# A change to a kernel

A Trainium2 kernel in raw Bass. Each change is traced through the code before it is run; then its result is given, and at the end why.

## The inputs

From the reference program:

~~~python
D_MODEL = 1024
BATCH = 1
SEQ = 256
DEPTH = 4
CHUNK = 64
N_MIXERS = 3
EPS = 1e-6
N_FOX = (DEPTH + 2) // 3
N_S5 = (DEPTH + 1) // 3
N_POOL = DEPTH // 3
FOX_HEADS = 16
FOX_HEAD_DIM = D_MODEL // FOX_HEADS
Q_BLOCK = 128
FOX_IN = 3 * D_MODEL + FOX_HEADS
FORGET_BIAS_CENTER = 3.0
S5_GROUP = 16
S5_GROUPS = D_MODEL // S5_GROUP
S5_STATE = 64
S5_DT_MIN = 1e-3
S5_DT_MAX = 1e-1
POOL_WINDOWS = (2, 4, 8, 16)
POOL_GROUPS = len(POOL_WINDOWS)
POOL_WIDTH = D_MODEL // POOL_GROUPS
D_FF = -(-8 * D_MODEL // (3 * 256)) * 256
F32 = jnp.float32
DEPTH_2 = 2
ROPE_BASE = 10000.0
LN_EPS = 1e-5
NEG = -1e30
RET_HEADS = 4
RET_DIM = 64
RET_W = RET_HEADS * RET_DIM
MLA_HEADS = 8
MLA_NOPE = 64
MLA_ROPE = 32
MLA_V = 64
MLA_Q_RANK = 256
MLA_KV_RANK = 128
MLA_W = MLA_HEADS * MLA_V
MLSTM_HEADS = 4
MLSTM_DIM = 64
MLSTM_W = MLSTM_HEADS * MLSTM_DIM
MLSTM_CONV = 4
MIX_W = RET_W + MLA_W + MLSTM_W
D_IN = sum(IN_SIZES)
D_FF_2 = 2816
N_EXPERTS = 8
TOP_K = 2
D_FF_EXPERT = 3584
def setup_inputs(seed=0):
    out = dict(first_inputs(seed))
    for name, value in second_inputs(seed + 1).items():
        if name != "x":
            out[name + "_2"] = value
    return out
def setup_inputs(seed=0):
    import zlib
    import numpy as np
    out = dict(_drawn_inputs(seed))
    spreads = {}
    factors = {'s5_a_re': 62.792,
     'pool_b': 7.781,
     'ret_gn_w_2': 28.514,
     'mla_q_norm_w_2': 8.0,
     'mla_kv_norm_w_2': 8.0,
     'mlstm_conv_b_2': 8.0,
     'mlstm_b_i_2': 8.0,
     'mlstm_gn_w_2': 8.0,
     'ln1_w_2': 3.332,
     'ln1_b_2': 3.355,
     'ln2_w_2': 3.801,
     'ln2_b_2': 3.406}
    for name, (base, spread) in spreads.items():
        noise = np.random.default_rng([zlib.crc32(name.encode()), seed]).standard_normal(out[name].shape)
        drawn = base * np.exp(spread * noise) if base else spread * noise
        out[name] = jnp.asarray(drawn.astype(out[name].dtype))
    for name, factor in factors.items():
        out[name] = (out[name] * factor).astype(out[name].dtype)
    return out
~~~

## The kernel

This version passes the check below. Parts that the changes do not touch are left out, as marked.

~~~python
from contextlib import ExitStack
import numpy as np
import concourse.bass as bass
from concourse import mybir
P = 128
S = 256
TT = S // P
D = 1024
KD = D // P
DEPTH1 = 4
N_HEADS = 16
HD = 64
# ... lines 13 to 15 left out
G5, C5, P5 = 64, 16, 64
GPT = P // C5
# ... lines 18 to 26 left out
RING = 3
PROB_X = 23552
SLOT = 6144
FC = 256
NSUB = FC // P
CAP = 96
NCK, CK = 32, 8
ARENA = 26384
LATE_AT = 17408
HALVES = (slice(0, 64), slice(64, 128))
# ... lines 37 to 45 left out
def constant_table():
# ... lines 47 to 54 left out
    up = np.where(q >= k, 0.0, NEG)
# ... lines 56 to 88 left out
    half = np.where(np.arange(P) < 64, -1.0, 1.0)[:, None]
# ... lines 90 to 127 left out
    def up(self, name, n=1):
        self.count[name] = self.count.get(name, 0) + n
        return self.value(name)
# ... lines 131 to 133 left out
        reg, adds, before, rounds = self.loops.pop()
# ... lines 135 to 146 left out
def build(nc, inp, table, out):
# ... lines 148 to 150 left out
    with ctx:
        def sb(name, shape, dt=F32):
            return ctx.enter_context(nc.sbuf_tensor(name, shape, dt))
        def sem(name):
            return ctx.enter_context(nc.semaphore(name))
        ring = sb("ring", [P, RING, SLOT])
# ... lines 157 to 159 left out
        const = sb("const", [P, n_early])
        vec = sb("vec", [P, P])
        vec_rows = sb("vec_rows", [P, P])
        arena = sb("arena", [P, ARENA])
# ... lines 164 to 167 left out
        ps = ctx.enter_context(nc.psum_tensor("ps", [P, 8, 512], F32))
        def cst(name, p=P, lo=0, n=None):
            a, width = const_at[name]
            if a >= n_early:
                a += LATE_AT - n_early
                return arena[0:p, a + lo:a + (width if n is None else lo + n)]
            return const[0:p, a + lo:a + (width if n is None else lo + n)]
        ident = cst("ident")
# ... lines 176 to 207 left out
        wT = cv(8, GPT, P)
        v_g = cv(8, GPT, CK, C5)
        k_all = cv(8, CK, C5)
        uT = cv(8, S)
        b_zip = cv(C5 + G5 * 2 * C5)
# ... lines 213 to 216 left out
        bb = b_zip[:, C5:].rearrange("p (g c) -> p g c", c=2 * C5)[:, :, 0:C5]
        bb_turn = k_all.rearrange("p a b c -> p (a b) c")
        c_T = uT.rearrange("p a b -> p (a b)").rearrange("p (a k n) -> p a k n", a=2, k=8)
        b_own = arena[:, 14592:15616].rearrange("p (g c) -> p g c", c=C5)
        b_other = arena[:, 15616:16640].rearrange("p (g c) -> p g c", c=C5)
# ... lines 222 to 225 left out
        d_own = arena[:, 1664:1792].rearrange("p (k c) -> p k c", c=C5)
        turn_n = arena[:, 0:2048].rearrange("p (g n) -> p g n", n=NCK)
        whole_n = arena[:, 2048:4096].rearrange("p (g n) -> p g n", n=NCK)
        mag_n = whole_n
        part_a = arena[:, 0:1024].rearrange("p (a n) -> p a n", a=2)
        part_b = arena[:, 1024:2048].rearrange("p (a n) -> p a n", a=2)
        cos_n, sin_n, z_n = (ring[:, i, 4096:6144].rearrange("p (k n) -> p k n", k=4) for i in range(3))
# ... lines 233 to 242 stand in the diff
        row_tmp = cv(2, D)
        rowv = arena[:, 15360:17408].rearrange("p (a n) -> p a n", a=2)
        r_qk = arena[:, 0:1024].rearrange("p (a n) -> p a n", a=4)
# ... lines 246 to 283 left out
        def expert_slot(n):
            return ring[:, n, :] if n < RING else last_slot
# ... lines 286 to 293 left out
        full_dve = sem("psum_full_for_dve")
# ... lines 295 to 297 left out
        dve_to_act = sem("dve_result_for_act")
        dve_to_pe = sem("dve_result_for_pe")
        act_step = sem("act_step_done")
        dve_step = sem("dve_step_done")
# ... lines 302 to 305 left out
        act_to_pe = sem("act_result_for_pe")
        s5_loaded = sem("s5_parameters_loaded")
        c_ready = sem("s5_output_rows_ready")
        turned_ready = sem("s5_input_maps_ready")
        turned_full = sem("s5_input_maps_turned")
# ... lines 311 to 317 stand in the diff
        ex_loaded = [sem(f"expert_gate_up_loaded{i}") for i in range(RING + 1)]
        ex_down_loaded = [sem(f"expert_down_loaded{i}") for i in range(RING + 1)]
        ex_released = [sem(f"expert_gate_up_released{i}") for i in range(RING + 1)]
# ... lines 321 to 338 left out
        def _(sp):
            t = Tally()
            use = [0]
            sp.dma_start(x[:, :, :], inp["x"][0].rearrange("(t p) d -> p t d", p=P)).then_inc(x_loaded, 16)
            sp.dma_start(const[:, :], table[:, 0:n_early]).then_inc(const_loaded, 16)
            def slot_free():
                slot = use[0] % RING
                use[0] += 1
                if use[0] > RING:
                    sp.wait_ge(released[slot], t.up(f"released{slot}"))
                return slot
            def piece(w, c0, n, kt=KD):
                slot = slot_free()
                dst = ring[:, slot, 0:kt * n].rearrange("p (k n) -> p k n", n=n)
                src = w.rearrange("(k p) n -> p k n", p=P)[:, :, c0:c0 + n]
                cuts = [0, (kt + 2) // 3, (2 * kt + 2) // 3, kt] if kt > 2 else None
                if cuts:
                    for a, b in zip(cuts, cuts[1:]):
                        sp.dma_start(dst[:, a:b], src[:, a:b]).then_inc(loaded[slot], 16)
                else:
                    third = n // 4
                    for a, b in ((0, third), (third, 2 * third), (2 * third, n)):
                        sp.dma_start(dst[:, :, a:b], src[:, :, a:b]).then_inc(loaded[slot], 16)
            def chunk(gate, up, down, f0):
                slot = slot_free()
                for i, w in enumerate((gate, up)):
                    sp.dma_start(ring[:, slot, i * 2048:(i + 1) * 2048].rearrange("p (k n) -> p k n", n=FC),
                                 w.rearrange("(k p) n -> p k n", p=P)[:, :, bass.ds(f0, FC)]).then_inc(loaded[slot], 16)
                sp.dma_start(ring[:, slot, 4096:6144].rearrange("p (s n) -> p s n", n=D),
# ... lines 368 to 372 left out
            def fox(j):
# ... lines 374 to 376 left out
                for c0 in (0, 512, 1024, 1536):
                    piece(w, c0, 512)
                for c0 in (0, 512):
                    piece(inp["fox_w_out"][j], c0, 512)
# ... lines 381 to 386 stand in the diff
                piece(inp["pool_w"][0].rearrange("g c d -> (g c) d"), 0, S)
            fox(0)
            ffn(("a", 0))
# ... lines 390 to 395 left out
            def hybrid(l):
                w = inp["w_in_2"][l]
                for c0, n in ((0, 512), (512, 512), (1440, 512), (1952, 520), (1024, 416)):
                    piece(w, c0, n)
                piece(inp["mla_w_uq_2"][l], 0, 768, kt=2)
                piece(inp["mla_w_ukv_2"][l], 0, D, kt=1)
                for c0 in (0, 512):
                    piece(inp["w_out_2"][l], c0, 512)
# ... lines 404 to 406 left out
            def expert_chunk(gate, up, down, f0, first):
                n = t.up("expert_chunk") - 1
                slot = n % M_RING
                if first and slot < RING:
                    sp.wait_ge(released[slot], t.count[f"released{slot}"] + 1)
                elif first:
                    sp.wait_ge(x_ready, 13)
                else:
                    sp.wait_ge(ex_released[slot], t.up(f"ex_released{slot}"))
                at = expert_slot(slot)
                for i, w in enumerate((gate, up)):
                    sp.dma_start(at[:, i * 2048:(i + 1) * 2048].rearrange("p (k n) -> p k n", n=FC),
                                 w.rearrange("(k p) n -> p k n", p=P)[:, :, bass.ds(f0, FC)]).then_inc(ex_loaded[slot], 16)
                if not first:
                    sp.wait_ge(ex_down_released[slot], t.up(f"ex_down_released{slot}"))
                sp.dma_start(at[:, 4096:6144].rearrange("p (s n) -> p s n", n=D),
                             down[bass.ds(f0, FC), :].rearrange("(s p) n -> p s n", p=P)).then_inc(ex_down_loaded[slot], 16)
            def moe_pass(b):
                for e in range(N_EXP):
# ... lines 426 to 434 left out
                    with sp.Fori(0, M_ROUNDS - done) as i:
# ... lines 436 to 443 left out
            sp.wait_ge(overflow_ready, 1)
            more = sp.value_load(overflow[0:1, 0:1], min_val=0, max_val=1)
            with sp.If(more > 0):
                for b in range(1, PASSES):
                    moe_pass(b)
            sp.wait_ge(out_stored, 16)
        @block.scalar
        def _(act):
# ... lines 452 to 467 left out
            def drain(ins):
                ins.then_inc(drained_act, 1)
                return t.up("drained_act")
            def full():
                act.wait_ge(full_act, t.up("full_act"))
# ... lines 473 to 479 left out
            def xT_banks(g, for_dve=False):
                for j in (0, 2):
                    full()
                    for kk in range(2):
                        k = 2 * j + kk
                        ins = act.activation(xT[:, k, :], ps[:, j, kk * S:(kk + 1) * S], ACT.Copy,
# ... lines 486 to 499 left out
            def s5_maps(c):
                if c == 0:
                    act.wait_ge(s5_loaded, S5_LOADS)
                    act.activation(dt5, dt5, ACT.Exp).then_inc(act_to_dve, 1)
                    act.wait_ge(dve_to_act, t.up("dve_to_act"))
# ... lines 505 to 507 left out
                if c >= 3:
                    T = c - 3
                    act.wait_ge(turned_full, T + 1)
                    b = 2 * ((c - 1) % 2)
                    act.activation(wT[:, T, :, :].rearrange("p (b j) n -> p b (j n)", b=2), ps[:, b:b + 2, :], ACT.Copy)\
                       .then_inc(turned_kept, 1)
            def fox(j):
# ... lines 515 to 521 left out
                for i in range(4):
                    full()
                    drain(act.activation(qT[:, 2 * i:2 * i + 2, :],
                                         ps[:, (5 + i) % 8, :].rearrange("p (a b) -> p a b", b=S), ACT.Copy,
                                         scale=HD ** -0.5))
                attend(8)
            def attend(pairs):
                for i in range(pairs + 2):
                    if i >= 2:
                        full()
                        drain(act.activation(probT[:, i % 2, :, :], ps[:, 4:6, 0:3 * P], ACT.Copy))
                    if i < pairs:
                        act.wait_ge(dve_to_act, t.up("dve_to_act"))
# ... lines 535 to 540 left out
            def s5():
                rms_xT(3, VEC_AT["mix_norm_g"] + KD)
                act.wait_ge(dve_to_act, t.up("dve_to_act"))
                turns = turn_n.rearrange("p (k g) n -> p k (g n)", k=4)
                act.activation(sin_n, turns, ACT.Sin, scale=cst("turn_scale"))
                then(act.activation(cos_n, turns, ACT.Sin, scale=TWO_PI / 2))
                then(act.activation(cos_n, cos_n, ACT.Square))
# ... lines 548 to 555 stand in the diff
                                         ACT.Copy))
                def swap(p):
                    full()
                    act.activation(turned_s[0:64, p, :], ps[64:P, 4 + p, :], ACT.Copy)
                    act.activation(turned_s[64:P, p, :], ps[0:64, 4 + p, :], ACT.Copy).then_inc(act_to_dve, 1)
                def other_half(p):
                    act.wait_ge(dve_to_act, t.up("dve_to_act"))
                    act.activation(part_b[0:64, p % 2, :], z_n[64:P, p, :], ACT.Copy)
                    act.activation(part_b[64:P, p % 2, :], z_n[0:64, p, :], ACT.Copy).then_inc(act_to_dve, 1)
# ... lines 565 to 589 stand in the diff
                        act.activation(glu[:, 2 * c + i, :], ps[:, 4 * c + 2 + i, :], ACT.Sigmoid).then_inc(act_to_dve, 1)
            rms_xT(1, VEC_AT["mix_norm_g"])
            fox(0)
            rms_xT(2, VEC_AT["ffn_norm_g"])
# ... lines 594 to 610 left out
            def ln():
                act.wait_ge(dve_to_act, t.up("dve_to_act"))
                act.activation(small[:, 4:6], small[:, 44:46], ACT.Sqrt, bias=eps2).then_inc(act_to_dve, 1)
            def hybrid(l):
                xT_banks(None)
                full()
                drain(act.activation(r_qk, ps[:, 4:6, :].rearrange("p b (a n) -> p (b a) n", a=2), ACT.Copy))
                for i in range(TT):
                    full()
                    act.activation(r_v[:, i, :], ps[:, 6 + i, 0:S], ACT.Copy)
                    drain(act.activation(r_g[:, i, :], ps[:, 6 + i, S:2 * S], ACT.Silu))
                for i in range(TT):
                    full()
                    act.activation(m_v[:, i, :, 0:HD], ps[:, 4 + i, 0:S].rearrange("p (h n) -> p h n", n=HD), ACT.Copy)
# ... lines 625 to 632 left out
                act.wait_ge(dve_to_act, t.up("dve_to_act"))
                act.activation(m_qk, m_qk, ACT.Silu).then_inc(act_to_pe, 1)
                full()
                drain(act.activation(vec_ml[:, 0:8], ps[:, 5, 0:8], ACT.Exp))
                for p in range(2):
                    act.wait_ge(dve_to_act, t.up("dve_to_act"))
                    act.activation(probT[:, p], probT[:, p], ACT.Exp).then_inc(act_to_dve, 1)
                for i in range(TT):
                    full()
                    ins = act.activation(c_rows[:, i, :], ps[:, i, 0:384], ACT.Copy)
                    act.wait_ge(drained_act, drain(ins))
                full()
                drain(act.activation(kr_T[64:96, :], ps[64:96, 2, 0:S], ACT.Copy))
# ... lines 646 to 652 left out
                for c in range(3):
                    src = ps[:, 6 + c // 2, (c % 2) * S:(c % 2 + 1) * S]
                    wv = v_col("mla_q_norm_w_2", 2 * l + c) if c < 2 else v_col("mla_kv_norm_w_2", l)
                    ins = act.activation(cT[:, c, :], src, ACT.Copy, scale=wv)
                drain(ins)
                act.wait_ge(dve_to_act, t.up("dve_to_act"))
                act.activation(vec_ml[:, 32:48], vec_ml[:, 32:48], ACT.Sqrt, scale=1.0 / HD, bias=eps2).then_inc(act_to_dve, 1)
                for n, b in enumerate((0, 1, 2, 4)):
                    full()
                    drain(act.activation(q_mla[0:96, 2 * n:2 * n + 2, :], ps[0:96, b, :].rearrange("p (a n) -> p a n", a=2),
                                         ACT.Copy, scale=MLA_SCALE))
                full()
                for c in range(4):
                    name, dst = ("ret_gn_w_2", c) if c < 2 else ("mlstm_gn_w_2", 4 + c)
                    ins = act.activation(mixT[:, dst, :], ps[:, 5 + c // 2, (c % 2) * S:(c % 2 + 1) * S], ACT.Copy,
                                         scale=v_col(name, 2 * l + c % 2))
                drain(ins)
                for n in range(4):
                    full()
                    drain(act.activation(k_mla[0:HD, 2 * n:2 * n + 2, :],
                                         ps[0:HD, (0, 1, 2, 4)[n], :].rearrange("p (a n) -> p a n", a=2), ACT.Copy))
# ... lines 674 to 683 left out
            def moe_pass():
                def xe_copy(e):
                    full()
                    drain(act.activation(xe_two[:, e % 2].rearrange("p (b a) n -> p b (a n)", b=2), ps[:, 6:8, 0:4 * CAP],
                                         ACT.Copy))
                def y_rows_copy():
                    full()
                    drain(act.activation(y_e[0:CAP, :].rearrange("p (b n) -> p b n", b=2), ps[0:CAP, 2:4, :], ACT.Copy))
# ... lines 692 to 697 left out
                for e in range(N_EXP):
# ... lines 699 to 710 left out
                    drain(act.activation(yT_e.rearrange("p (b a) n -> p b (a n)", b=2), ps[:, 4:6, 0:4 * CAP], ACT.Copy))
                y_rows_copy()
            xT_banks(None)
            act.wait_ge(dve_to_act, t.up("dve_to_act"))
# ... lines 715 to 756 left out
        def _(pe):
            t = Tally()
            use = [0]
            holder = {}
# ... lines 761 to 765 left out
            def claim(*banks):
                for b in banks:
                    if b in holder:
                        pe.wait_ge(*holder.pop(b))
            def to_act(ins, *banks):
                ins.then_inc(full_act, 1)
                tk = (drained_act, t.up("drained_act"))
                for b in banks:
                    holder[b] = tk
                return tk
            def to_dve(ins, *banks):
                ins.then_inc(full_dve, 1)
                tk = (drained_dve, t.up("drained_dve"))
                for b in banks:
                    holder[b] = tk
                return tk
# ... lines 782 to 788 left out
            def to_x(ins, *banks):
                ins.then_inc(full_dve, 1)
                tk = (x_ready, t.up("x_ready"))
# ... lines 792 to 809 left out
            def turn(src, for_dve=False):
                tks = []
# ... lines 812 to 826 left out
            def xT_ready(tks):
                for tk in tks[2:]:
                    pe.wait_ge(*tk)
            def rms_xT(for_dve=False):
                pe.wait_ge(dve_to_pe, t.up("dve_to_pe"))
                tks = turn(xn, for_dve)
# ... lines 833 to 874 left out
            def mix_out(plain=True):
                for c in range(2):
                    slot, w = wslot(512)
                    for i in range(TT):
# ... lines 879 to 883 left out
                        else:
                            to_dve(ins, b)
                    release(slot)
            def fox(j):
                slot, w = wslot(528)
                claim(0)
                to_act(feats(ps[0:16, 0, 0:S], w, 512, 16, xT), 0)
                for i in range(TT):
                    claim(1 + i)
                    ins = rows(ps[:, 1 + i, :], xT, i, w, 0, 512)
                    to_dve(ins, 1 + i)
                release(slot)
                slot, w = wslot(512)
                for i in range(TT):
                    claim(3 + i)
                    ins = rows(ps[:, 3 + i, :], xT, i, w, 0, 512)
                    to_dve(ins, 3 + i)
                release(slot)
                b = 5
                for to in (to_act, to_dve):
                    for c in range(2):
                        slot, w = wslot(512)
                        for m in range(4):
# ... lines 907 to 909 left out
                            if m % 2 == 1:
                                tk = to(ins, b % 8)
                                b += 1
                        release(slot)
                        if to is to_act:
                            q_tk = tk
                pe.wait_ge(*q_tk)
                pe.wait_ge(*tk)
                pe.wait_ge(dve_to_pe, t.up("dve_to_pe"))
                def scores(i, o, q0, n):
# ... lines 920 to 922 left out
                    for r in range(2):
                        pr, h = slice(HD * r, HD * r + HD), 2 * i + r
                        ins = pe.matmul(o[:, r], lhsT=ident[pr, HD * r + h:HD * r + h + 1].to_broadcast([HD, P]),
# ... lines 926 to 930 left out
            def s5_inputs(i):
                if i == 8:
                    pe.wait_ge(c_ready, 1)
                    claim(0, 1, 2, 3)
                    for a in range(2):
                        for k in range(8):
                            ins = pe.transpose(ps[:, 2 * a + k // 4, (k % 4) * P:(k % 4 + 1) * P], c_in[:, a, k, :], ident)
                    to_dve(ins, 0, 1, 2, 3)
                if i == 9:
                    claim(4)
                    for a in range(2):
                        ins = pe.transpose(ps[:, 4, a * G5:(a + 1) * G5], lam_in[0:G5, a, :], ident[0:G5, 0:G5])
                    to_dve(ins, 4)
            def s5_maps(c):
                b = 2 * ((c - 1) % 2)
                if 3 <= c < N_CH:
                    T = c - 3
                    pe.wait_ge(turned_ready, T + 1)
                    for j in range(GPT):
                        ins = pe.transpose(ps[:, b + j // 4, (j % 4) * P:(j % 4 + 1) * P], wT[:, T, j, :], ident)
                    ins.then_inc(turned_full, 1)
                if c == N_CH:
                    pe.wait_ge(maps_ready, 1)
                    for T in range(8):
                        for half in range(2):
                            for q in range(4):
                                j = 2 * q + half
                                g = T * GPT + j
                                a = 2 * C5 * g + (0 if half else C5)
                                ins = pe.matmul(ps[32 * q:32 * q + 32, b + T // 4, (T % 4) * P:(T % 4 + 1) * P],
                                                lhsT=b_zip[:, a:a + 2 * C5],
                                                rhs=v_g[:, T, j, :, :].rearrange("p t c -> p (t c)"),
                                                start=(half == 0), stop=(half == 1))
                    ins.then_inc(kernel_full, 1)
            def s5():
                rms_xT()
                for c in range(2):
                    slot, w = wslot(512)
                    for m in range(4):
# ... lines 970 to 972 left out
                        ins = feats(ps[:, b, (m % 2) * S:(m % 2 + 1) * S], w, m * P, P, xT)
                        if m % 2 == 1:
                            tk = to_act(ins, b)
# ... lines 976 to 982 stand in the diff
                        for q in range(4):
# ... lines 984 to 990 stand in the diff
                        tk = (to_act, to_dve)[j // 2 % 2](ins, j // 2)
                        if j == 5:
                            act_tk = tk
                pe.wait_ge(*act_tk)
                pe.wait_ge(*tk)
                for T in range(8):
                    p = T // 2
                    if T % 2 == 0:
# ... lines 999 to 1021 stand in the diff
                    for j in range(GPT):
                        for q in range(4):
                            T = 4 * i + q
                            k, c0 = T // 2, (T % 2) * S + j * NCK
                            ins = pe.matmul(ps[32 * q:32 * q + 32, 4 + 2 * i + j // 4, (j % 4) * P:(j % 4 + 1) * P],
# ... lines 1027 to 1047 stand in the diff
                        slot, w = wslot(512)
                        for i in range(TT):
                            b = 4 * c + 2 * half + i
                            claim(b)
                            ins = rows(ps[:, b, :], gT, i, w, 0, 512)
                            if half:
                                ins.then_inc(full_act, 1)
                                holder[b] = (x_ready, t.value("x_ready") + 1)
                            else:
                                to_dve(ins, b)
                        release(slot)
                t.up("x_ready")
            def pool():
                pe.wait_ge(dve_to_pe, t.up("dve_to_pe"))
                slot, w = wslot(S)
                for i in range(TT):
                    for c in range(2):
# ... lines 1065 to 1069 left out
                        to_dve(ins, 2 * i + c)
                release(slot)
                t.up("x_ready")
            def attend(pairs, scores, v_of, beside=None):
                pt = {}
                for i in range(pairs + 3):
                    if i < pairs:
# ... lines 1077 to 1080 left out
                        to_dve(ins, b0, b0 + 1)
                    if 2 <= i <= pairs + 1:
                        pe.wait_ge(dve_to_pe, t.up("dve_to_pe"))
                        claim(4, 5)
                        for r in range(2):
                            for c in range(3):
                                ins = pe.transpose(ps[:, 4 + r, c * P:(c + 1) * P],
                                                   pair_prob(i - 2)[:, r, c * P:(c + 1) * P], ident)
                        pt[i - 2] = to_act(ins, 4, 5)
                    if i >= 3:
# ... lines 1091 to 1101 left out
                        tk = to_dve(ins, b)
                    if beside:
                        beside(i)
                pe.wait_ge(*tk)
# ... lines 1106 to 1109 left out
            to_dve(pe.transpose(ps[:, 7, 0:VEC_TOTAL], vec_rows[0:VEC_TOTAL, :], ident[0:VEC_TOTAL, 0:VEC_TOTAL]), 7)
# ... lines 1111 to 1128 left out
            def hybrid(l):
# ... lines 1130 to 1136 left out
                tk = to_act(ins, 4, 5)
                slot, w = wslot(512)
                for i in range(TT):
                    claim(6 + i)
                    rv_tk = to_act(rows(ps[:, 6 + i, :], xT, i, w, 0, 512), 6 + i)
                release(slot)
                pe.wait_ge(*tk)
# ... lines 1144 to 1206 left out
                pe.wait_ge(act_to_pe, t.up("act_to_pe"))
# ... lines 1208 to 1258 left out
                for n, b in enumerate((0, 1, 2, 4)):
# ... lines 1260 to 1262 left out
                    tk = to_act(ins, b)
# ... lines 1264 to 1270 left out
                pe.wait_ge(*tk)
# ... lines 1272 to 1288 left out
            def moe_pass():
# ... lines 1290 to 1322 left out
                for e in range(N_EXP):
# ... lines 1324 to 1326 left out
                    def gate_up():
# ... lines 1328 to 1331 left out
                        for half in range(2):
                            w = expert_slot(slot)[:, half * 2048:(half + 1) * 2048].rearrange("p (k n) -> p k n", n=FC)
                            for s in range(NSUB):
                                c0 = (half * NSUB + s) * CAP
# ... lines 1336 to 1409 left out
        def _(dve):
# ... lines 1411 to 1417 left out
            def signal(which, n=1):
                signal_op().then_inc(which, n)
            def drain(ins):
                ins.then_inc(drained_dve, 1)
                return t.up("drained_dve")
            def full():
                dve.wait_ge(full_dve, t.up("full_dve"))
# ... lines 1425 to 1488 left out
            def attend(pairs, mask, o_of, beside=None):
                m = cst(mask).unsqueeze(1).to_broadcast([P, 2, 3 * P])
                for i in range(pairs + 3):
                    if i < pairs:
# ... lines 1493 to 1497 left out
                        dve.tensor_reduce(small[:, c + 2:c + 4], pair_prob(i)[:, :, P:3 * P], AX.X, ALU.max, negate=True)\
                           .then_inc(dve_to_act, 1)
# ... lines 1500 to 1528 left out
            def s5_maps(c):
# ... lines 1530 to 1544 left out
                def output_map(T):
                    gs = slice(T * GPT, (T + 1) * GPT)
                    o = v_g[:, T, :, :, :]
                    tmp = v_g[:, 7, :, :, :] if T < 7 else bb_turn.rearrange("p (j t) c -> p j t c", t=CK)
                    pr = p_re[:, 0:CK, gs].rearrange("p t j -> p j t").unsqueeze(3).to_broadcast([P, GPT, CK, C5])
                    pi = p_im[:, 0:CK, gs].rearrange("p t j -> p j t").unsqueeze(3).to_broadcast([P, GPT, CK, C5])
                    c0, c1 = (c_T[:, a, T, :].rearrange("p (j c) -> p j c", c=C5).unsqueeze(2).to_broadcast([P, GPT, CK, C5])
                              for a in range(2))
                    tt(o, pr, c0, ALU.mult)
                    then(tt(tmp, pi, c1, ALU.mult))
                    then(tt(o, o, tmp, ALU.add))
                if c == 0:
# ... lines 1557 to 1563 left out
                    ts(t1, t1, 3.1415925, -3.1415925, ALU.min, ALU.max).then_inc(dve_to_act, 1)
                if c == 1:
# ... lines 1566 to 1589 left out
                    then(ts(t2, k_im, cst("half_sign"), None, ALU.mult))
                    then(ts(t3, k_re, cst("half_sign"), -1.0, ALU.mult, ALU.mult))
# ... lines 1592 to 1602 left out
                    for n in (1, 2, 4):
                        xr, xi = (v[:, 1:n + 1, :] for v in (p_re, p_im))
                        yr, yi = (v[:, n:n + 1, :].to_broadcast([P, n, G5]) for v in (p_re, p_im))
# ... lines 1606 to 1615 left out
                if 3 <= c <= 8:
                    input_map(c - 1)
                    for T in {3: (0,), 4: (1,), 5: (2,), 6: (3, 4), 7: (5,), 8: (6, 7)}[c]:
                        output_map(T)
                if c == 8:
                    signal(maps_ready, 1)
                if c == N_CH - 1:
                    d5 = VEC_AT["s5_d"]
                    then(tt(d_own, vec[:, d5:d5 + 8].unsqueeze(2).to_broadcast([P, 8, C5]),
                            cst("own_channel").unsqueeze(1).to_broadcast([P, 8, C5]), ALU.mult))
                    dve.wait_ge(kernel_full, 1)
                    b = 2 * ((N_CH - 1) % 2)
                    then(dve.tensor_copy(k_all.rearrange("p (b k) t c -> p b (k t c)", b=2), ps[:, b:b + 2, :]))
                    then(tt(k_all[:, :, 0, :], k_all[:, :, 0, :], d_own, ALU.add))
            def s5():
                tt = dve.tensor_tensor
                rms_xT(VEC_AT["mix_norm_g"] + KD)
                def per_n(v):
                    return v.unsqueeze(2).to_broadcast([P, G5, NCK])
                toks = cst("chunk_tokens").unsqueeze(1).to_broadcast([P, G5, NCK])
# ... lines 1636 to 1638 left out
                then(tt(whole_n, per_n(phi_lo), toks, ALU.mult))
                then(tt(turn_n, turn_n, whole_n, ALU.add))
                then(dve.tensor_scalar(whole_n, turn_n, MAGIC, MAGIC, ALU.add, ALU.subtract))
                then(tt(turn_n, turn_n, whole_n, ALU.subtract))
# ... lines 1643 to 1667 stand in the diff
                               (part_a[:, p % 2, :], part_b[:, p % 2, :], z_n[:, p, :]))
                    tt(part_a[:, p % 2, :], z_n[:, p, :], cos_n[:, p, :], ALU.mult)
                    then(tt(part_b[:, p % 2, :], part_b[:, p % 2, :], sin_n[:, p, :], ALU.mult))
                    dve.memset(z[:, :, 0:1], 0.0)
                    ins = tt(z[:, :, 1:NCK], a[:, :, 0:NCK - 1], b[:, :, 0:NCK - 1], ALU.subtract)
# ... lines 1673 to 1697 stand in the diff
                        dve.wait_ge(act_to_dve, t.up("act_to_dve"))
                        b = 4 * c + i
                        tt = dve.tensor_tensor
                        dve.wait_ge(drained_dve, drain(tt(glu[:, 2 * c + i, :], glu[:, 2 * c + i, :], ps[:, b, :], ALU.mult)))
# ... lines 1702 to 1704 left out
            def pool():
                dve.wait_ge(late_loaded, 16)
                for g, w in enumerate(WINDOWS):
# ... lines 1708 to 1714 left out
                    then(dve.tensor_tensor(cur, cur, cst(f"pool{w}").unsqueeze(1).to_broadcast([P, 2, S]), ALU.mult))
# ... lines 1716 to 1754 left out
            def ln():
# ... lines 1756 to 1762 left out
                ins.then_inc(dve_to_act, 1)
# ... lines 1764 to 1802 left out
            def hybrid(l):
# ... lines 1804 to 1827 left out
                dve.memset(m_v[:, :, :, HD:HD + 1], 1.0).then_inc(dve_to_act, 1)
# ... lines 1829 to 1888 left out
                dve.tensor_reduce(v16, ta, AX.X, ALU.add).then_inc(dve_to_act, 1)
# ... lines 1890 to 1927 left out
            def moe_pass(b):
# ... lines 1929 to 1940 left out
                def add_rows():
                    for i in range(TT):
                        for c in range(2):
                            full()
                            o = acc[:, i, c * 512:(c + 1) * 512]
                            drain(dve.tensor_tensor(o, o, ps[:, (2 + c, 6 + c)[i], :], ALU.add))
# ... lines 1947 to 1973 left out
            dve.tensor_tensor(dif[:, :, 0:1], mx[:, :, 1:2], mx[:, :, 0:1], ALU.subtract).then_inc(dve_to_act, 1)
# ... lines 1975 to 2017 left out
~~~

## The check

Each version is built for the chip and then run in the instruction-level simulator with its race detector on. The run must end, and the outputs must be finite and agree with the reference within bounds. A version can fail by a data race, a semaphore race, a deadlock, NaN or inf, wrong values, a read of memory that it has not written, or a refusal by the build. The simulator fills memory that was never written with NaN and refuses most reads of bytes that still belong to an earlier tile.

## Change 1, to the kernel above

~~~diff
--- before.py
+++ after.py
@@ -233,10 +233,13 @@
         u_ck = xT.rearrange("p a b -> p (a b)").rearrange("p (j t n) -> p j t n", j=GPT, t=8)
         y_rows = xT.rearrange("p a b -> p (a b)").rearrange("p (i t j c) -> p i t j c", i=2, t=CK, j=GPT)
         gT = v_g.rearrange("p a b c d -> p (a b c d)")[:, 0:2048].rearrange("p (a b) -> p a b", b=S)
+        taps_a = ring[:, 0, 0:4096].rearrange("p (a n) -> p a n", a=4)
+        taps_b = wT[:, 0:4].rearrange("p a b c -> p a (b c)")
+        def taps_of(T):
+            return taps_a[:, T] if T < 4 else taps_b[:, T - 4]
         turned_s = b_zip[:, 0:2048].rearrange("p (k n) -> p k n", k=4)
         glu = arena[:, 2048:4096].rearrange("p (a n) -> p a n", a=4)
-        def by_chunk(v):
-            return v.rearrange("p a (n t) -> p a n t", t=CK)
+        u_by = uT.rearrange("p a (t n) -> p a t n", t=CK)
         cv = Carve()
         cv(TT, D)
         pool_s = cv(2, 2, S)
@@ -311,7 +314,8 @@
         turned_kept = sem("s5_input_maps_kept")
         maps_ready = sem("s5_output_maps_ready")
         kernel_full = sem("s5_short_kernels_full")
-        maps_used = sem("s5_input_maps_used")
+        taps_done = sem("s5_first_taps_done")
+        y_added = sem("s5_rows_added")
         spread_ready = sem("s5_short_kernels_spread")
         late_loaded = sem("late_constants_loaded")
         S5_LOADS = 16 * 11
@@ -381,6 +385,7 @@
             def s5():
                 piece(inp["s5_w_in"][0], 0, 512)
                 piece(inp["s5_w_in"][0], 512, 512)
+                sp.wait_ge(taps_done, 1)
                 for c0 in (0, D, 512, D + 512):
                     piece(inp["s5_w_glu"][0], c0, 512)
             def pool():
@@ -548,8 +553,8 @@
                 act.activation(cos_n, cos_n, ACT.Identity, scale=-2.0, bias=one).then_inc(act_to_dve, 1)
                 for i in range(4):
                     full()
-                    drain(act.activation(uT[:, 2 * i:2 * i + 2, :], ps[:, 4 + i, :].rearrange("p (a b) -> p a b", b=S),
-                                         ACT.Copy))
+                    drain(act.activation(u_by[:, 2 * i:2 * i + 2].rearrange("p a t n -> p a n t"),
+                                         ps[:, 4 + i, :].rearrange("p (a n t) -> p a n t", a=2, t=CK), ACT.Copy))
                 for b in (0, 2):
                     full()
                     drain(act.activation(u_ck[:, 2 * b:2 * b + 2, :, :].rearrange("p j t n -> p (j t n)"), ps[:, b, :],
@@ -565,25 +570,31 @@
                 def short_part(p):
                     full()
                     drain(act.activation(uT[:, 2 * p:2 * p + 2, :].rearrange("p a n -> p (a n)"), ps[:, p, :], ACT.Copy))
+                def long_part(i):
+                    for half in range(2):
+                        full()
+                        drain(act.activation(y_rows[:, i, :, 4 * half:4 * half + 4, :].rearrange("p t j c -> p j t c"),
+                                             ps[:, 4 + 2 * i + half, :].rearrange("p (j t c) -> p j t c", j=4, t=CK),
+                                             ACT.Copy))
+                def gelu(i):
+                    act.wait_ge(dve_to_act, t.up("dve_to_act"))
+                    return act.activation(gT[:, 4 * i:4 * i + 4, :], gT[:, 4 * i:4 * i + 4, :], ACT.Gelu_apprx_tanh)
                 swap(0)
                 swap(1)
                 other_half(0)
                 swap(2)
                 other_half(1)
                 swap(3)
+                short_part(0)
+                short_part(1)
+                long_part(0)
                 other_half(2)
-                short_part(0)
+                gelu(0)
                 other_half(3)
-                for p in (1, 2, 3):
-                    short_part(p)
-                for i in range(2):
-                    full()
-                    drain(act.activation(y_rows[:, i, :, 0:4, :].rearrange("p t j c -> p j t c"),
-                                         ps[:, 4 + 2 * i, :].rearrange("p (j t c) -> p j t c", j=4, t=CK), ACT.Copy))
-                act.wait_ge(dve_to_act, t.up("dve_to_act"))
-                act.activation(gT[:, 0:4, :], gT[:, 0:4, :], ACT.Gelu_apprx_tanh)
-                act.wait_ge(dve_to_act, t.up("dve_to_act"))
-                act.activation(gT[:, 4:8, :], gT[:, 4:8, :], ACT.Gelu_apprx_tanh).then_inc(act_to_pe, 1)
+                short_part(2)
+                short_part(3)
+                long_part(1)
+                gelu(1).then_inc(act_to_pe, 1)
                 for c in range(2):
                     for i in range(TT):
                         full()
@@ -976,7 +987,6 @@
                     release(slot)
                 pe.wait_ge(*tk)
                 claim(0, 1, 2, 3)
-                u_by = by_chunk(uT)
                 a0 = const_at["pick"][0]
                 for j in range(GPT):
                     for half in range(2):
@@ -984,7 +994,7 @@
                             a = a0 + 2 * C5 * j + (0 if half else C5)
                             ins = pe.matmul(ps[32 * q:32 * q + 32, j // 2, (j % 2) * S:(j % 2 + 1) * S]
                                             .rearrange("p (t n) -> p t n", n=NCK),
-                                            lhsT=const[:, a:a + 2 * C5], rhs=u_by[:, :, :, CK - 1 - (2 * q + half)],
+                                            lhsT=const[:, a:a + 2 * C5], rhs=u_by[:, :, CK - 1 - (2 * q + half), :],
                                             start=(half == 0), stop=(half == 1))
                             carry(ins)
                     if j % 2:
@@ -999,23 +1009,24 @@
                         claim(4 + p)
                     for j in range(GPT):
                         c0 = (T % 2) * S + j * NCK
-                        ins = pe.matmul(ps[:, 4 + p, c0:c0 + NCK], lhsT=wT[:, T, j, :], rhs=u_ck[:, j, T, :],
-                                        start=True, stop=True)
-                    if T % 2 == 0:
-                        ins.then_inc(maps_used, 1)
-                    else:
+                        for h in HALVES:
+                            ins = pe.matmul(ps[h, 4 + p, c0:c0 + NCK], lhsT=wT[:, T, j, h], rhs=u_ck[:, j, T, :],
+                                            start=True, stop=True)
+                    if T % 2 == 1:
                         ins.then_inc(full_act, 1)
                         holder[4 + p] = (drained_dve, t.up("drained_dve"))
                 def short(p):
                     claim(p)
-                    pe.wait_ge(spread_ready, p + 1)
                     for T in (2 * p, 2 * p + 1):
-                        o = ps[:, p, (T % 2) * S:(T % 2 + 1) * S].rearrange("p (n t) -> p n t", t=CK)
+                        pe.wait_ge(spread_ready, T + 1)
+                        o = ps[:, p, (T % 2) * S:(T % 2 + 1) * S]
                         for k in range(CK):
-                            ins = pe.matmul(o[:, :, k:CK],
-                                            lhsT=wT[:, T, :, :].rearrange("p j n -> p (j n)")[:, k * P:(k + 1) * P],
-                                            rhs=u_by[:, T, :, 0:CK - k], start=(k == 0), stop=(k == CK - 1))
-                    return to_act(ins, p)
+                            for h in HALVES:
+                                ins = pe.matmul(o[h, k * NCK:S], lhsT=taps_of(T)[:, k * P + h.start:k * P + h.stop],
+                                                rhs=uT[:, T, 0:S - k * NCK], start=(k == 0), stop=(k == CK - 1))
+                                if T == 4 and k == h.start == 0:
+                                    ins.then_inc(taps_done, 1)
+                    to_act(ins, p)
                 def long(i):
                     pe.wait_ge(dve_to_pe, t.up("dve_to_pe"))
                     claim(4 + 2 * i, 5 + 2 * i)
@@ -1027,21 +1038,21 @@
                                             lhsT=z_n[:, k, c0:c0 + NCK],
                                             rhs=v_g[:, T, j, :, :].rearrange("p t c -> p (t c)"), start=True, stop=True)
                         if j == 3:
-                            a_tk = to_act(ins, 4 + 2 * i)
-                    return a_tk, to_dve(ins, 5 + 2 * i)
-                def turn_rows(i, tks):
-                    for tk in tks:
-                        pe.wait_ge(*tk)
+                            to_act(ins, 4 + 2 * i)
+                    return to_act(ins, 5 + 2 * i)
+                def turn_rows(i, tk):
+                    pe.wait_ge(*tk)
                     claim(4 + 2 * i, 5 + 2 * i)
                     for k in range(CK):
-                        ins = pe.transpose(ps[:, 4 + 2 * i + k // 4, (k % 4) * P:(k % 4 + 1) * P], y_rows[:, i, k, :, :].rearrange("p j c -> p (j c)"), ident)
-                    to_dve(ins, 4 + 2 * i, 5 + 2 * i)
-                for p in range(4):
-                    short(p)
-                tks = long(0)
-                turn_rows(0, tks)
-                tks = long(1)
-                turn_rows(1, tks)
+                        ins = pe.transpose(ps[:, 4 + 2 * i + k // 4, (k % 4) * P:(k % 4 + 1) * P],
+                                           y_rows[:, i, k, :, :].rearrange("p j c -> p (j c)"), ident)
+                    ins.then_inc(full_dve, 1)
+                    for b in (4 + 2 * i, 5 + 2 * i):
+                        holder[b] = (y_added, i + 1)
+                for i in range(2):
+                    short(2 * i)
+                    short(2 * i + 1)
+                    turn_rows(i, long(i))
                 pe.wait_ge(act_to_pe, t.up("act_to_pe"))
                 for c in range(2):
                     for half in range(2):
@@ -1643,25 +1654,25 @@
                 signal(dve_to_act, 1)
                 then(dve.tensor_copy(mag_n, per_n(mag8)))
                 then(dve.memset(mag_n[:, :, 0:1], 0.0))
+                def spread(T):
+                    return tt(taps_of(T).rearrange("p (t j c) -> p t j c", j=GPT, c=C5),
+                              k_all[:, T, :, :].unsqueeze(2).to_broadcast([P, CK, GPT, C5]),
+                              cst("row_group").unsqueeze(1).unsqueeze(3).to_broadcast([P, CK, GPT, C5]), ALU.mult)\
+                        .then_inc(spread_ready, 1)
+                for T in range(4):
+                    spread(T)
                 mag_p = mag_n.rearrange("p (k g) n -> p k (g n)", k=4)
                 for b in (1, 3):
                     full()
                     drain(dve.tensor_copy(u_ck[:, 2 * b:2 * b + 2, :, :].rearrange("p j t n -> p (j t n)"), ps[:, b, :]))
                 dve.wait_ge(act_to_dve, t.up("act_to_dve"))
-                def spread(T):
-                    return tt(wT[:, T, :, :].rearrange("p j n -> p (j n)").rearrange("p (t j c) -> p t j c", j=GPT, c=C5),
-                              k_all[:, T, :, :].unsqueeze(2).to_broadcast([P, CK, GPT, C5]),
-                              cst("row_group").unsqueeze(1).unsqueeze(3).to_broadcast([P, CK, GPT, C5]), ALU.mult)
                 def back(p):
-                    dve.wait_ge(maps_used, p + 1)
-                    spread(2 * p)
                     dve.wait_ge(act_to_dve, t.up("act_to_dve"))
                     drain(tt(part_a[:, p % 2, :], ps[:, 4 + p, :], cos_n[:, p, :], ALU.mult))
                     then(tt(part_b[:, p % 2, :], turned_s[:, p, :], sin_n[:, p, :], ALU.mult))
                     then(tt(part_a[:, p % 2, :], part_a[:, p % 2, :], part_b[:, p % 2, :], ALU.add))
                     dve.tensor_tensor_scan(z_n[:, p, :], mag_p[:, p, :], part_a[:, p % 2, :], 0.0, ALU.mult, ALU.add)\
                        .then_inc(dve_to_act, 1)
-                    spread(2 * p + 1).then_inc(spread_ready, 1)
                 def forth(p):
                     dve.wait_ge(act_to_dve, t.up("act_to_dve"))
                     a, b, z = (v.rearrange("p (g n) -> p g n", n=NCK) for v in
@@ -1673,25 +1684,28 @@
                     then(ins)
                     if p % 2:
                         signal(dve_to_pe, 1)
+                def add_rows(i):
+                    full()
+                    o = gT[:, 4 * i:4 * i + 4, :].rearrange("p a (n t) -> p a n t", t=CK)
+                    u = u_by[:, 4 * i:4 * i + 4].rearrange("p a t n -> p a n t")
+                    y = ps[:, 4 + 2 * i:6 + 2 * i, :].rearrange("p b (t q n) -> p q n (b t)", q=4, n=NCK)
+                    tt(o, y, u, ALU.add).then_inc(y_added, 1)
+                    dve.wait_ge(y_added, i + 1)
+                    signal(dve_to_act, 1)
                 back(0)
                 back(1)
                 forth(0)
+                forth(1)
                 back(2)
-                forth(1)
+                spread(4)
+                spread(5)
+                add_rows(0)
                 back(3)
+                spread(6)
+                spread(7)
                 forth(2)
                 forth(3)
-                for i in range(2):
-                    full()
-                    drain(dve.tensor_copy(y_rows[:, i, :, 4:8, :].rearrange("p t j c -> p j t c"),
-                                          ps[:, 5 + 2 * i, :].rearrange("p (j t c) -> p j t c", j=4, t=CK)))
-                    full()
-                    o, u = (by_chunk(v[:, 4 * i:4 * i + 4, :]) for v in (gT, uT))
-                    y = ps[:, 4 + 2 * i:6 + 2 * i, :].rearrange("p b (t q n) -> p q n (b t)", q=4, n=NCK)
-                    drain(tt(o, y, u, ALU.add))
-                    if i == 0:
-                        signal(dve_to_act, 1)
-                signal(dve_to_act, 1)
+                add_rows(1)
                 for c in range(2):
                     for i in range(TT):
                         full()
~~~

### Trace

1. Hunks in order.
   - Views: `taps_a` is ring slot 0, columns 0:4096. `taps_b` is `wT[:, 0:4]`. `u_by` turns `uT` into a (t n) layout.
   - Semaphores: `maps_used` goes; `taps_done` and `y_added` arrive.
   - SP: a wait on `taps_done` before the GLU pieces.
   - ACT: `uT` is drained transposed; `long_part` and `gelu` are added; `short_part`, `long_part` and `other_half` are reordered.
   - PE: the `rhs` slice of the pick matmuls; the input-map and `short` matmuls split by `HALVES`; `long`, `turn_rows` and the final loop reworked.
   - DVE: `spread` moves; `add_rows` is added; the order of `back` and `forth` changes.

2. Does `taps_a` overwrite weights still in use? On PE, `fox` takes 1 + 1 + 4 slots and `mix_out` 2, so 8. The ffn has 2816/256 = 11 chunks, giving 19 pieces. The two `s5_w_in` pieces are then numbers 19 and 20, in slots 1 and 2. Slot 0 last held piece 18, the last ffn chunk, whose matmuls precede the residual sum that DVE's `rms_xT` normalises. `cos_n` is columns 4096:6144 of the slot, so it is disjoint. The exact SP lines for the ffn are left out; on this count slot 0 is free.

3. Can the GLU load (piece 21, slot 0) overtake the reads of `taps_a`? `sp.wait_ge(taps_done, 1)` is met by the T = 4, k = 0, first-half matmul; `k == h.start == 0` holds once. The Trainium skill's TensorE page says matmuls start and complete in program order, so T = 0..3 have been read by then. SP owes PE nothing before that point, so this wait closes no cycle.

4. Are the input maps read before `spread(4..7)` overwrites `wT[:, 0:4]`? `spread(4)` follows `back(2)`, whose ACT wait is at least as late as `swap(2)`. `swap(2)` consumes the third `full_act` of the group, raised after T = 5. Maps 0 to 3 are therefore read, and this removal of `maps_used` holds.

5. PSUM accumulation in `short`: each half writes 64 partitions, two separate quadrants, so one half's start does not clear the other's bits. T = 2p finishes all k before T = 2p+1 starts in the same bank. k = 0 covers all 256 columns; k = 7 covers 224:256, with rhs 0:32. The sums are sound.

6. `full_act` order. PE: T = 1, 3, 5, 7, then short 0, short 1, long 0 (two), short 2, short 3, long 1 (two). ACT: swaps 0 to 3, short_part 0 and 1, long_part 0 (two), short_part 2 and 3, long_part 1 (two). They match. `full_dve` is raised once per `turn_rows` and awaited once per `add_rows`.

7. `dve_to_act` order. DVE raises it in back 0, back 1, back 2, add_rows 0, back 3, add_rows 1. ACT waits in other_half 0, 1, 2, gelu 0, other_half 3, gelu 1. They match.

8. `act_to_dve` order, counting the `cos_n` increment as 1. ACT raises:
   - swap(0) = 2, swap(1) = 3, other_half(0) = 4, swap(2) = 5, other_half(1) = 6, swap(3) = 7, other_half(2) = 8, other_half(3) = 9.

   The old DVE order was back 0, back 1, forth 0, back 2, forth 1, back 3, forth 2, forth 3, which consumes 2 to 9 in matching roles. The new order is back 0 (2), back 1 (3), forth 0 (4), forth 1 (5), back 2 (6), back 3 (7), forth 2 (8), forth 3 (9). So `forth(1)` now waits for 5, which is `swap(2)`, while its data comes with increment 6.

9. Does anything else order `forth(1)` behind `other_half(1)`? ACT writes `part_b[0:64, p % 2, :]` and `part_b[64:P, p % 2, :]` with p = 1, then raises 6. DVE in `forth(1)` runs `then(tt(part_b[:, p % 2, :], part_b[:, p % 2, :], sin_n[:, p, :], ALU.mult))`, reading and writing the same `part_b[:, 1, :]`. Its only cross-engine wait is `dve.wait_ge(act_to_dve, t.up("act_to_dve"))`, at 5. `other_half(1)` waits for the scan of `back(1)`, which precedes `forth(1)` but does not place the copy before it. After `swap(2)` ACT may still be copying while DVE multiplies. No edge covers the pair. It is a read after write and a write after write on the same arena bytes.

10. How close is it in time? `other_half(1)` can start once the scan of `back(1)` ends and `swap(2)` is done, and DVE spends four operations in `forth(0)` meanwhile. The copy may well finish first, so values could even be right. The pair still has no ordering, which a race detector examines. `back(2)` then waits for 6, already past `swap(2)`, so it has what it needs.

11. Remaining places. `y_rows` overlays `u_ck` in `xT`; `long_part(0)` comes after T = 7 has signalled, so `u_ck` is spent. `gT` overlays `v_g` T = 0 and 1, both read by `long(0)`, before either `add_rows`. `long(0)` claims banks 4 and 5 against the drains of back 0 and 1. `short(2)` needs `spread_ready` 5, raised without any dependence on `short(2)`, so no cycle forms.

12. Ranking: the sole fault found is the shifted `act_to_dve` count at `forth(1)`. It leaves ACT's write and DVE's access to `part_b[:, 1, :]` unordered. No build refusal or deadlock precedes it. The forecast is a data race reported there.

Verdict before the run: it fails with a data race (chance of passing: 12 in 100).

### Result

The version failed with a data race.

~~~text
RaceCondition: Single-core race (core 0)
READ(arena) without proper synchronization with prior op WRITE(arena) which is Activation instruction #126, but this READ is only synchronized with Activation instructions through #125.
Prior Instruction I-2788 : ACT Activation wait:S[dve_result_for_act]>=12 out=[dt.float32@arena_set+1536:[[26384, 64], [1, 512]]] in=[dt.float32@ring_set+1196544:[[18432, 64], [1, 512]], 0, 1, 0] func=ActivationFunctionType.Copy 
Current Instruction I-26564 : DVE TensorTensor out=[dt.float32@arena_set+1536:[[26384, 128], [1, 512]]] in=[dt.float32@arena_set+1536:[[26384, 128], [1, 512]], dt.float32@ring_set+10752:[[18432, 128], [1, 512]]] op=AluOpType.mult  update:S[dve_step_done]++1
~~~

## Trying a fix

Steps 8 and 9 found it. The read at arena column 1536 is `forth(1)` on `part_b[:, 1, :]`; I-2788, Activation #126, opens `other_half(1)`, beyond the #125 that was waited for. ACT must raise 5 from `other_half(1)`: swapping it with `swap(2)` keeps DVE's new order.

~~~diff
--- before.py
+++ after.py
@@ -583,6 +583,6 @@
                 swap(1)
                 other_half(0)
+                other_half(1)
                 swap(2)
-                other_half(1)
                 swap(3)
                 short_part(0)
~~~

Count 5 now comes from `other_half(1)` and 6 from `swap(2)`, which `forth(1)` and `back(2)` wait for; 7 to 9 keep their roles. The `full_act` and `dve_to_act` sequences stay as they were, and `other_half(1)` needs only the scan of `back(1)`, so no cycle forms. `back(2)` still covers T = 5 before `spread(4)`. The risk is a second fault hidden so far, in the new tap layout or in the assumed state of ring slot 0. Chance of passing: 86 in 100.

The patched version passed the check.

The pass confirms that count 5 now stands for the copy that `forth(1)` reads and that the new count order holds in the check; the patched version was not run on a chip. It cures the fault and adds no semaphore. It gives up the chance for `swap(2)` to run before the scan of `back(1)` ends. Moving `back(2)` before `forth(1)` on DVE would be another place to mend; that was not run.

## Why change 1 failed

A wait for at least a count stands for the instruction that raises that count, not for the one whose data follows. The rule comes from the code's counting on `act_to_dve`. Before the change the line order protected the copy: `back(2)` took `swap(2)`, and `forth(1)` the increment after it. The Trainium skill's architecture page calls unsynchronised concurrent access a real hazard, so a chip could read a stale `part_b`; not run.

The trace in hindsight. Steps 8 and 9 decided it, by pairing each increment with its wait, and they hold. Step 2 rested on left-out ffn lines and said so. The pass of the patched version settles, for the simulator, the doubts of steps 2 to 7 and 11: ring slot 0, the removed `maps_used`, the split matmuls and the other semaphore orders gave no fault there. Step 10's remark that the values might come out right stays open; not run. The run of the patched version showed no second fault.

To carry over. When a change reorders the producers or the consumers of one shared counting semaphore, list the producer's increments and the consumer's waits in order, and check that each wait's number is the increment of the instruction whose data it uses, or a later one of the same in-order producer, unless another wait already orders that instruction first.
